# A change to a kernel

A Trainium2 kernel in Tile for eight cores. Each change is traced through the code before it is run; then its result is given, and at the end why.

## The inputs

From the reference program:

~~~python
D_MODEL = 1024
BATCH = 1
SEQ = 512
DEPTH = 2
GRID_W = 64
CTX_LEN = 256
HEAD_DIM = 64
GQA_Q_HEADS = 8
GQA_KV_HEADS = 2
GQA_GROUP = GQA_Q_HEADS // GQA_KV_HEADS
DIFF_HEADS = 4
DIFF_V_DIM = 2 * HEAD_DIM
CONV_CH = 512
CONV_WIDTH = 31
D_FF = -(-8 * D_MODEL // (3 * 256)) * 256
Q_BLOCK = 128
ROPE_THETA = 10000.0
EPS = 1e-6
ATTN_SCALE = HEAD_DIM ** -0.5
GQA_Q_W = GQA_Q_HEADS * HEAD_DIM
GQA_KV_W = GQA_KV_HEADS * HEAD_DIM
DIFF_QK_W = DIFF_HEADS * 2 * HEAD_DIM
DIFF_V_W = DIFF_HEADS * DIFF_V_DIM
CONV_IN_W = 2 * CONV_CH
IN_WIDTHS = (GQA_Q_W, GQA_KV_W, GQA_KV_W, DIFF_QK_W, DIFF_QK_W, DIFF_V_W, CONV_IN_W)
D_IN = sum(IN_WIDTHS)
IN_OFFSETS = tuple(int(v) for v in np.cumsum(IN_WIDTHS)[:-1])
N_BRANCH = 3
kernel_name = "hybrid_gqa_diffattn_conformer_prefix_dit"
~~~

The reference program's inputs, by name, type and shape, before any split over the cores:

~~~text
x: bfloat16 [1, 512, 1024]
c: bfloat16 [1, 1024]
ctx: bfloat16 [1, 256, 1024]
c_ctx: bfloat16 [1024]
w_mod: bfloat16 [2, 1024, 6144]
b_mod: bfloat16 [2, 6144]
g_norm1: bfloat16 [2, 1024]
w_in: bfloat16 [2, 1024, 3328]
w_gate: bfloat16 [2, 1024, 3072]
b_gate: bfloat16 [2, 3072]
g_q_gqa: bfloat16 [2, 64]
g_k_gqa: bfloat16 [2, 64]
g_q_diff: bfloat16 [2, 64]
g_k_diff: bfloat16 [2, 64]
lambda_q1: bfloat16 [2, 64]
lambda_k1: bfloat16 [2, 64]
lambda_q2: bfloat16 [2, 64]
lambda_k2: bfloat16 [2, 64]
g_subln: bfloat16 [2, 128]
w_dw: bfloat16 [2, 31, 512]
b_dw: bfloat16 [2, 512]
g_conv_ln: bfloat16 [2, 512]
b_conv_ln: bfloat16 [2, 512]
w_a: bfloat16 [2, 512, 1024]
w_b: bfloat16 [2, 512, 1024]
w_c: bfloat16 [2, 512, 1024]
w_out: bfloat16 [2, 1024, 1024]
g_norm2: bfloat16 [2, 1024]
w_ffn_in: bfloat16 [2, 1024, 5632]
w_ffn_out: bfloat16 [2, 2816, 1024]
~~~

## The kernel

This version passes the check below. Parts that the changes do not touch are left out, as marked.

~~~python
import math
import ml_dtypes
import numpy as np
from concourse import bass, mybir
AF = mybir.ActivationFunctionType
ALU = mybir.AluOpType
AX = mybir.AxisListType
BF = mybir.dt.bfloat16
F32 = mybir.dt.float32
I32 = mybir.dt.int32
FR = mybir.dt.float32r
G8 = [list(range(8))]
# ... lines 13 to 15 left out
NT = 768
CT = 256
# ... lines 18 to 46 left out
class Kernel:
    def __init__(self, tc, ins, outs):
        self.tc, self.nc, self.ins, self.out = tc, tc.nc, ins, outs[0]
        self.cm = None
        self.recent = []
    def open_block(self, name, sems, bufs, skip=0):
# ... lines 53 to 55 left out
        self.cm = self.tc.collective(
            replica_groups=G8, shared_outs=[t[:] for t in self.r.values()], sems=sems + skip, stream=name
        )
        self.cc = self.cm.__enter__()
        self.free = list(self.cc.sems)[skip:]
# ... lines 61 to 63 left out
    def send(self, *transfers):
        sem = self.free.pop(0)
# ... lines 66 to 69 left out
    def load(self, out, in_, pace=None):
        nc = self.nc
        if pace is not None:
            if len(self.recent) >= pace:
                nc.sync.keepalive_nop([nc.sync.lower_ap(self.recent[-pace])])
            self.recent.append(out)
        nc.sync.dma_start(out=out, in_=in_)
    def fence(self, ap):
        self.nc.sync.keepalive_nop([self.nc.sync.lower_ap(ap)])
    def psA(self):
        return self.pA.tile([128, 2, 512], F32, name="psA", tag="A")
    def psS(self):
        return self.pS.tile([128, 512], F32, name="psS", tag="S")
    def psT(self):
        return self.pS.tile([128, 1024], BF, name="psT", tag="S")
    def rsqrt(self, v, n, eps):
        y = self.sb.tile([128, n], F32, name="rs_y", tag=f"rs_y{n}", bufs=3)
        x = self.sb.tile([128, n], F32, name="rs_x", tag=f"rs_x{n}", bufs=3)
        self.nc.gpsimd.tensor_scalar(out=x[:], in0=v, scalar1=eps, scalar2=None, op0=ALU.add)
        self.nc.gpsimd.tensor_tensor(out=y[:], in0=x[:], in1=self.mhalf[:, 0:n], op=ALU.pow)
# ... lines 90 to 125 stand in the diff
                self.ffn_phase(1)
    def open_b0(self):
        sb = self.sb
        b = {f"sr{c}": (sb, [128, 8, 2], F32, {"tag": f"sr{c}"}) for c in range(3)}
        b.update({f"hT{c}": (self.ph, [128, 8, CT], FR, {}) for c in range(3)})
        self.open_block("b0", 6, b, skip=40)
    def open_attn(self, l):
        sb = self.sb
        lat = l == 1
        chunks = (1, 2) if lat else (0, 1, 2)
        b = {}
        if not lat:
            b["csr0"] = (sb, [128, 8, 4], F32, {"tag": "csr0"})
        b["csr1"] = (sb, [128, 8, 8], F32, {"tag": "csr1"})
        for c in chunks:
            b[f"og{c}"] = (sb, [128, 4, CT], BF, {"tag": f"og{c}"})
            b[f"od{c}"] = (sb, [128, 8, 128], BF, {"tag": f"od{c}"})
            b[f"oc{c}"] = (sb, [128, 4, CT], BF, {"tag": f"oc{c}"})
        self.open_block(f"at{l}", (len(chunks) * 3 + (1 if lat else 2)), b)
    def open_ffn(self, l):
        sb, ph = self.sb, self.ph
        chunks = (1, 2) if l else (0, 1, 2)
        b = {}
        for c in chunks:
            b[f"m{c}"] = (ph, [128, 8, CT], BF, {"tag": f"hT{c}_0"})
            b[f"sr{c}"] = (sb, [128, 8, 2], F32, {"tag": f"sr{c}"})
            b[f"h{c}"] = (ph, [128, 8, CT], BF, {"tag": f"hT{c}_1"})
        for c in chunks[:2]:
            b[f"f{c}"] = (ph, [128, 8, 2, CT], BF, {"tag": "hr", "bufs": 2})
            b[f"fb{c}"] = (ph, [128, 6, CT], BF, {"tag": "hrb", "bufs": 2})
        n = len(chunks) * 3 + 2
# ... lines 157 to 161 left out
    def open_next(self):
        sb, ph = self.sb, self.ph
        b = {"f2": (ph, [128, 8, 2, CT], BF, {"tag": "hr", "bufs": 2}), "fb2": (ph, [128, 6, CT], BF, {"tag": "hrb", "bufs": 2})}
        for c in range(3):
            b[f"sr{c}"] = (sb, [128, 8, 2], F32, {"tag": f"sr{c}"})
            b[f"hT{c}"] = (ph, [128, 8, CT], BF, {"tag": f"hT{c}_0"})
        self.open_block("nx", 7, b)
    def setup(self):
        nc, sb, ins = self.nc, self.sb, self.ins
# ... lines 171 to 177 left out
        W = self.W = [{}, {}]
# ... lines 179 to 183 left out
        cin = self.ph.tile([16, 128], BF, name="cin")
        load(cin[0:8, :], ins["c"][0].rearrange("(k p) -> k p", p=128))
        load(cin[8:16, :], ins["c_ctx"].rearrange("(k p) -> k p", p=128))
# ... lines 187 to 192 left out
        self.wmod(0, [0, 1])
# ... lines 194 to 198 left out
        self.onesr = sb.tile([128, 128], FR, name="onesr")
        nc.vector.tensor_copy(self.onesr[:], onesf[:, 64:192])
        self.half = sb.tile([128, 2, 128], FR, name="half")
        nc.vector.tensor_copy(self.half[:, 1], onesf[:, 0:128])
        nc.vector.memset(onesf[:, 0:64], 1.0)
        nc.vector.memset(onesf[:, 128:192], 0.0)
        nc.vector.tensor_copy(self.half[:, 0], onesf[:, 64:192])
# ... lines 206 to 213 left out
        nc.scalar.activation(out=cth[:], in_=cin[:], func=AF.Tanh, scale=0.5)
        nc.vector.scalar_tensor_tensor(out=cth[:], in0=cth[:], scalar=1.0, in1=cin[:], op0=ALU.add, op1=ALU.mult)
# ... lines 216 to 228 left out
        self.vec = sb.tile([128, 90], F32, name="vec")
        nc.vector.tensor_copy(self.vec[:, 0:16], pv[:, 0:16])
        self.xf = sb.tile([128, NT], F32, name="xf")
        for c in range(3):
            px = self.psT()
            for b in range(2):
                nc.tensor.transpose(px[:, b * 128 : (b + 1) * 128], xin[:, 2 * c + b, :], self.idb[:])
            nc.vector.tensor_copy(self.xf[:, c * CT : (c + 1) * CT], px[:, 0:CT])
        self.mod = [sb.tile([128, 6, 2], F32, name=f"mod{l}") for l in range(2)]
        self.aa = [sb.tile([128, 2, 2], F32, name=f"aa{l}") for l in range(2)]
        self.gtm = [sb.tile([128, 2, 2], F32, name=f"gtm{l}") for l in range(2)]
    def setup2(self):
# ... lines 241 to 247 stand in the diff
            cs = slice(64 * h, 64 * h + 64)
            load(vrow2[6:8, cs], ins["b_dw"][:, :])
            load(vrow2[8:10, cs], ins["g_conv_ln"][:, :])
            load(vrow2[10:12, cs], ins["b_conv_ln"][:, :])
            load(vrow2[12:74, cs], ins["w_dw"].rearrange("l t c -> (l t) c"))
        gsub = self.ph.tile([128, 2, 128], BF, name="gsub")
        load(gsub[:], ins["g_subln"][:, :].partition_broadcast(128))
        lamt = self.ph.tile([128, 4, 2, 64], BF, name="lamt")
        for i, nm in enumerate(("lambda_q1", "lambda_k1", "lambda_q2", "lambda_k2")):
            load(lamt[:, i], ins[nm][:, :].partition_broadcast(128))
        self.idr = sb.tile([128, 128], FR, name="idr")
        nc.vector.tensor_copy(self.idr[:], self.idf[:])
        self.k0 = sb.tile([64, NT], FR, name="k0")
        self.q0 = sb.tile([64, NT], FR, name="q0")
        self.kd = sb.tile([128, NT], FR, name="kd")
        self.qd = sb.tile([128, 384], FR, name="qd")
# ... lines 264 to 272 left out
        nc.vector.tensor_copy(self.vec[:, 16:90], pv[:, 0:74])
        wh = sb.tile([128, 62], F32, name="wh")
        nc.vector.tensor_scalar_mul(out=wh[:], in0=self.vec[:, 28:90], scalar1=0.5)
        id2 = sb.tile([128, 64], F32, name="id2")
        nc.vector.tensor_tensor(out=id2[:], in0=self.idf[:, 0:64], in1=self.idf[:, 64:128], op=ALU.add)
        self.wh, self.id2 = wh, id2
        self.hb = sb.tile([128, 6], F32, name="hb")
        nc.vector.tensor_scalar_mul(out=self.hb[:], in0=self.vec[:, 16:22], scalar1=0.5)
        self.lnh = sb.tile([128, 4], F32, name="lnh")
        nc.vector.tensor_scalar_mul(out=self.lnh[:], in0=self.vec[:, 24:28], scalar1=0.5)
        self.gsubs, self.nlam = [], []
        for l in range(2):
# ... lines 285 to 287 left out
            self.gsubs.append(gsl)
# ... lines 289 to 292 left out
            nc.vector.tensor_reduce(out=ld[:], in_=lp[:], axis=AX.X, op=ALU.add)
# ... lines 294 to 296 left out
            nc.vector.tensor_scalar(out=nl[:], in0=nl[:], scalar1=-lam_init, scalar2=None, op0=ALU.add)
            self.nlam.append(nl)
        self.wd = [self.build_wd(0)]
    def wmod(self, l, qs):
        W = self.W[l].setdefault("mod", {})
        src = self.ins["w_mod"][l].rearrange("(k p) (q n) -> q p k n", p=128, q=6)
        for q in qs:
            W[q] = self.ph.tile([128, 8, 128], BF, name=f"wmod{l}_{q}", tag="wst", bufs=4 if l == 0 and q < 2 else 3)
            self.load(W[q][:], src[q][:, :, bass.ds(self.spid * 128, 128)], pace=3)
# ... lines 306 to 322 left out
    def weights0(self):
        nc, w, ph = self.nc, self.W[0], self.ph
        w["qkv"] = ph.tile([128, 8, 448], FR, name="wqkv0")
        w["dq"] = ph.tile([128, 8, 128], FR, name="wdq0")
        w["cv"] = ph.tile([128, 8, 128], FR, name="wcv0")
        w["g"] = ph.tile([128, 3, 8, 128], FR, name="wg0")
        c = self.win_cols(0)
        def via(dst, *srcs):
            st = ph.tile([128, 8, 128], BF, name="wst", tag="wst", bufs=4)
            o = 0
            for s in srcs:
                n = s.shape[-1]
                self.load(st[:, :, o : o + n], s, pace=3)
                o += n
            nc.scalar.copy(dst, st[:, :, 0:o])
        q = w["qkv"]
        via(q[:, :, 0:128], c["gq"], c["gk"])
        via(q[:, :, 128:256], c["dk"])
        via(w["dq"][:], c["dq"])
        via(q[:, :, 256:320], c["gv"])
        via(q[:, :, 320:448], c["dv"])
        self.later = lambda: (
            via(w["cv"][:], c["ca"], c["cg"]),
            [via(w["g"][:, i], s) for i, s in enumerate(self.gate_cols(0))],
        )
    def weights1(self):
        w, ph = self.W[1], self.ph
        w["qkv"] = ph.tile([128, 8, 448], BF, name="wqkv1")
        w["dq"] = ph.tile([128, 8, 128], BF, name="wdq1")
        w["cv"] = ph.tile([128, 8, 128], BF, name="wcv1")
        w["g"] = ph.tile([128, 3, 8, 128], BF, name="wg1")
        c = self.win_cols(1)
        o = 0
        for nm in ("gq", "gk", "dk", "gv", "dv"):
            n = c[nm].shape[-1]
            self.load(w["qkv"][:, :, o : o + n], c[nm], pace=3)
            o += n
        self.load(w["dq"][:], c["dq"], pace=3)
        self.load(w["cv"][:, :, 0:64], c["ca"], pace=3)
        self.load(w["cv"][:, :, 64:128], c["cg"], pace=3)
        for i, s in enumerate(self.gate_cols(1)):
            self.load(w["g"][:, i], s, pace=3)
    def weights2(self, l):
        w, ins = self.W[l], self.ins
# ... lines 367 to 376 left out
    def weights3(self, l):
        w, ins = self.W[l], self.ins
        fin = ins["w_ffn_in"][l].rearrange("(k p) n -> p k n", p=128)
        w["fi"] = self.ph.tile([128, 8, 2, FS], BF, name=f"wfi{l}", tag="wfi")
        self.load(w["fi"][:, :, 0, :], fin[:, :, bass.ds(self.spid * FS, FS)], pace=3)
        self.load(w["fi"][:, :, 1, :], fin[:, :, bass.ds(self.spid * FS + FF, FS)], pace=3)
        w["fo"] = self.ph.tile([128, 8, 2, 128], BF, name=f"wfo{l}", tag="wfo")
        w["fo2"] = self.ph.tile([128, 6, 128], BF, name=f"wfo2{l}", tag="wfo2")
        srci = ins["w_ffn_out"][l].rearrange("(R i) n -> i R n", R=8)
        for k in range(2):
            self.load(w["fo"][:, :, k, :], srci[k * 128 : (k + 1) * 128], pace=3)
        srcr = ins["w_ffn_out"][l].rearrange("(R i) n -> R i n", R=8)
        for a in range(6):
# ... lines 390 to 397 stand in the diff
            self.load(gb[:, i], self.ins[nm][l : l + 1, :].partition_broadcast(128))
        self.load(rt, self.rope_d.rearrange("(b p) n -> p b n", p=128))
        src = self.rope_d.rearrange("(c r p) n -> p c r n", r=2, p=128)
        for c in range(2):
            self.load(rtd[:, c : c + 1, :], src[:, c, bass.ds(self.spid % 2, 1), :])
        gs, gsw = gg[:, 0], gg[:, 1]
        for i in range(4):
            nc.vector.tensor_scalar_mul(out=gs[:, i], in0=gb[:, i], scalar1=0.125 if i in (0, 3) else 1.0)
        gv = gs.rearrange("p i (a h f) -> p (i a) h f", h=2, f=16)
        gw = gsw.rearrange("p i (a h f) -> p (i a) h f", h=2, f=16)
        for h in range(2):
            nc.vector.tensor_copy(gw[:, :, h, :], gv[:, :, 1 - h, :])
        CG = sb.tile([128, 2, 10, 64], F32, name=f"CG{l}", tag="CG")
# ... lines 411 to 417 stand in the diff
                for hd, ty in enumerate(tys):
                    nc.vector.tensor_tensor(
                        out=Tv[:, :, hd, :], in0=tab, in1=g[:, ty, :].unsqueeze(1).to_broadcast([128, 2, 64]), op=ALU.mult
                    )
                nc.vector.tensor_tensor(
                    out=T[:, c, 8:10, :],
                    in0=rtd[:, c, o : o + 64].unsqueeze(1).to_broadcast([128, 2, 64]),
# ... lines 425 to 430 stand in the diff
        nc.vector.tensor_copy(GC[:, 8:10, :], gs[:, 3, :].unsqueeze(1).to_broadcast([128, 2, 64]))
        self.CG, self.SG, self.GC = CG, SG, GC
    def build_wd(self, l):
        wd = self.sb.tile([128, 31, 64], BF, name=f"wd{l}", tag="wd")
        self.nc.vector.tensor_tensor(
            out=wd[:],
            in0=self.id2[:].unsqueeze(1).to_broadcast([128, 31, 64]),
            in1=self.wh[:, l * 31 : (l + 1) * 31].unsqueeze(2).to_broadcast([128, 31, 64]),
            op=ALU.mult,
        )
        return wd
    def mods(self, l, qs):
        nc = self.nc
        q0, n = qs[0], len(qs)
        pm = self.psS()
        for i, q in enumerate(qs):
            for k in range(8):
                nc.tensor.matmul(
                    pm[:, 4 * i : 4 * i + 4], lhsT=self.W[l]["mod"][q][:, k, :], rhs=self.cT[:, k, :], start=(k == 0), stop=(k == 7)
                )
        m = self.mod[l]
        mv = m[:, q0 : q0 + n, :]
        pv = pm[:, 0 : 4 * n].rearrange("p (q v s) -> p q v s", v=2, s=2)
        nc.vector.tensor_tensor(
            out=mv, in0=pv[:, :, 0, :], in1=self.vec[:, l * 6 + q0 : l * 6 + q0 + n].unsqueeze(2).to_broadcast([128, n, 2]), op=ALU.add
        )
        nc.vector.tensor_tensor(out=mv, in0=pv[:, :, 1, :], in1=mv, op=ALU.add)
        if 1 in qs:
            self.scale_col(l, 0)
        if 4 in qs:
            self.scale_col(l, 1)
        if 5 in qs:
            for i, q in ((0, 2), (1, 5)):
                nc.vector.tensor_scalar_mul(out=self.gtm[l][:, i, :], in0=m[:, q, :], scalar1=0.5)
    def scale_col(self, l, i):
        nc = self.nc
        nc.vector.tensor_scalar(
# ... lines 468 to 470 left out
            scalar2=self.vec[:, 12 + 2 * i + l : 13 + 2 * i + l],
            op0=ALU.add,
            op1=ALU.mult,
        )
    def norm_a(self, i, c, key):
        nc, sb = self.nc, self.sb
        xs = self.xf[:, c * CT : (c + 1) * CT]
        sq = sb.tile([128, CT], BF, name="sq", tag="sq", bufs=2)
        nc.scalar.activation(out=sq[:], in_=xs, func=AF.Square, scale=1.0 / 32)
        ps = self.psS()
        for b in range(2):
            nc.tensor.matmul(ps[:, b : b + 1], lhsT=sq[:, b * 128 : (b + 1) * 128], rhs=self.onesb[:], start=True, stop=True)
        st = sb.tile([128, 2], F32, name="st", tag="st", bufs=3)
        nc.vector.tensor_copy(st[:], ps[:, 0:2])
        self.send((self.r[key][:], st[:], "R p f -> S p R f", None))
    def norm_b(self, l, i, c, key, dst):
        nc, sb = self.nc, self.sb
        s = 1 if c == 0 else 0
        xs = self.xf[:, c * CT : (c + 1) * CT]
        ss = sb.tile([128, 2], F32, name="ss", tag="ss", bufs=3)
        nc.vector.tensor_reduce(out=ss[:], in_=self.r[key][:].rearrange("p r b -> p b r"), axis=AX.X, op=ALU.add)
        rs = self.rsqrt(ss[:], 2, EPS)
        dg = sb.tile([128, 2, 128], FR, name="dg", tag="dg", bufs=2)
        for b in range(2):
            nc.vector.tensor_scalar(out=dg[:, b], in0=self.idf[:], scalar1=rs[:, b : b + 1], scalar2=None, op0=ALU.mult)
        pb = self.psS()
        nc.tensor.matmul(pb[:, 0:CT], lhsT=self.onesr[:], rhs=dg[:].rearrange("p b t -> p (b t)"), start=True, stop=True)
        hf = sb.tile([128, CT], F32, name="hf", tag="hf")
        nc.vector.scalar_tensor_tensor(
            out=hf[:], in0=xs, scalar=self.aa[l][:, i, s : s + 1], in1=pb[:, 0:CT], op0=ALU.mult, op1=ALU.mult
        )
        wide = l == 0 and i == 0
# ... lines 503 to 509 stand in the diff
            lt = lambda k: hT[:, k, b * 128 : (b + 1) * 128]
            for k in range(8):
                nc.tensor.matmul(
                    ps[:, 0, b * 256 : (b + 1) * 256], lhsT=lt(k), rhs=w["qkv"][:, k, 0:256], start=(k == 0), stop=(k == 7)
                )
            for k in range(8):
                nc.tensor.matmul(
                    ps[:, 1, 128 + b * 192 : 320 + b * 192], lhsT=lt(k), rhs=w["qkv"][:, k, 256:448], start=(k == 0), stop=(k == 7)
                )
        n = 8
        if queries:
            n = 10
            if l == 0:
                hq = ph.tile([128, 8, 128], FR, name="hq", tag="hq")
                nc.scalar.copy(hq[:], hT[:, :, bass.ds(self.apar * 128, 128)])
            for k in range(8):
                nc.tensor.matmul(
                    ps[:, 1, 0:128],
                    lhsT=hq[:, k, :] if l == 0 else hT[:, k, bass.ds(self.par * 128, 128)],
                    rhs=w["dq"][:, k, :],
# ... lines 530 to 535 stand in the diff
        sc = ph.tile([128, 3, 640], F32, name="sc", tag="hr", bufs=2)
        nc.scalar.activation(out=sc[:, 0, 0 : n * 64], in_=pq, func=AF.Square, scale=0.125)
        ss = sb.tile([128, n], F32, name="qss", tag=f"qss{n}", bufs=2)
        nc.vector.tensor_reduce(out=ss[:], in_=d3(sc[:, 0, 0 : n * 64]), axis=AX.X, op=ALU.add)
        rs = self.rsqrt(ss[:], n, EPS)
        xn = sc[:, 0, 0 : n * 64]
        nc.vector.tensor_tensor(out=d3(xn), in0=d3(pq), in1=rs[:].unsqueeze(2).to_broadcast([128, n, 64]), op=ALU.mult)
# ... lines 543 to 549 stand in the diff
        parts = [m1]
        if c:
            v = lambda a: a.rearrange("p (g h f) -> p g h f", h=2, f=16)
            sg = self.SG[:, c - 1].rearrange("p n d -> p (n d)")
            for h in range(2):
                nc.vector.tensor_tensor(
                    out=v(t2[:, 0 : n * 64])[:, :, h, :],
                    in0=v(xn)[:, :, 1 - h, :],
                    in1=v(sg[:, 0 : n * 64])[:, :, h, :],
# ... lines 559 to 564 stand in the diff
        for src, dst in blocks:
            for j, m in enumerate(parts):
                nc.tensor.matmul(
# ... lines 568 to 578 stand in the diff
        for k in range(8):
            nc.tensor.matmul(ps[:, 0:CT], lhsT=w["cv"][:, k, :], rhs=hT[:, k, :], start=(k == 0), stop=(k == 7))
        tg = sb.tile([64, CT], F32, name="cvt", tag="cvt")
        nc.scalar.activation(out=tg[:], in_=ps[64:128, 0:CT], func=AF.Tanh, scale=0.5)
        u = self.uc if c == 0 else self.ul
        o = 15 + (0 if c == 0 else (c - 1) * CT)
        for h in range(2):
            nc.vector.scalar_tensor_tensor(
                out=u[64 * h : 64 * h + 64, o : o + CT], in0=tg[:], scalar=1.0, in1=ps[0:64, 0:CT], op0=ALU.add, op1=ALU.mult
            )
    def conv_a(self, l, lat):
        nc, sb = self.nc, self.sb
        u = self.ul if lat else self.uc
# ... lines 592 to 598 stand in the diff
                if t >= 31:
# ... lines 600 to 614 stand in the diff
            for b in range(nb):
                o = (v * nb + b) * 2
                nc.tensor.matmul(pst[:, o : o + 2], lhsT=y[:, v, b * 128 : (b + 1) * 128], rhs=self.mask2[:], start=True, stop=True)
        n = 2 * nb
        st = sb.tile([128, 2 * n], F32, name="cst", tag="cst", bufs=2)
        nc.vector.tensor_scalar_mul(out=st[:], in0=pst[:, 0 : 2 * n], scalar1=1.0 / 512)
        self.send((self.r[f"csr{int(lat)}"][:], st[:], "R p f -> S p R f", None))
        return y
    def conv_b(self, l, lat, y):
        nc, sb = self.nc, self.sb
        hs = 256 if lat else 128
        nb = hs // 128
        n = 2 * nb
        sr = self.r[f"csr{int(lat)}"]
        ss = sb.tile([128, 2, n], F32, name="css", tag="css", bufs=2)
        nc.vector.tensor_reduce(
            out=ss[:].rearrange("p v n -> p (v n)"), in_=sr[:].rearrange("p r n -> p n r"), axis=AX.X, op=ALU.add
        )
        var = sb.tile([128, n], F32, name="cvar", tag="cvar", bufs=2)
        nc.vector.tensor_tensor(out=var[:], in0=ss[:, 0], in1=ss[:, 0], op=ALU.mult)
        nc.vector.tensor_tensor(out=var[:], in0=ss[:, 1], in1=var[:], op=ALU.subtract)
        nc.vector.tensor_scalar(out=var[:], in0=var[:], scalar1=0.0, scalar2=None, op0=ALU.max)
# ... lines 637 to 643 stand in the diff
                nc.vector.tensor_scalar(out=dg[:, (j % 2) * nb + j // 2], in0=self.idf[:], scalar1=sc[:, j : j + 1], scalar2=None, op0=ALU.mult)
            for h in range(2):
                nc.tensor.matmul(
                    pb[:, v, 0:hs],
                    lhsT=self.half[:, h],
                    rhs=dg[:, h * nb : (h + 1) * nb].rearrange("p b t -> p (b t)"),
                    start=(h == 0),
                    stop=(h == 1),
                )
        z = sb.tile([128, hs], F32, name="cz", tag="cz")
        nc.vector.tensor_tensor(out=z[:], in0=y[:, 0], in1=pb[:, 0, 0:hs], op=ALU.mult)
        nc.vector.tensor_tensor(out=z[:], in0=z[:], in1=pb[:, 1, 0:hs], op=ALU.subtract)
        nc.vector.tensor_scalar(
            out=z[:], in0=z[:], scalar1=self.lnh[:, l : l + 1], scalar2=self.lnh[:, 2 + l : 3 + l], op0=ALU.mult, op1=ALU.add
        )
        th = sb.tile([128, hs], F32, name="cth2", tag="cth2")
        nc.scalar.activation(out=th[:], in_=z[:], func=AF.Tanh)
        o = sb.tile([128, hs], BF, name="co", tag="co", bufs=2)
        nc.vector.scalar_tensor_tensor(out=o[:], in0=th[:], scalar=1.0, in1=z[:], op0=ALU.add, op1=ALU.mult)
# ... lines 663 to 669 left out
    def score(self, q, k, nkey, p):
        nc, sb = self.nc, self.sb
        ps = self.psA()
        pf = ps[:].rearrange("p a b -> p (a b)")
# ... lines 674 to 679 left out
        nc.scalar.activation(out=p, in_=pf[:, 0:nkey], func=AF.Exp, bias=mx[:], accum_out=sm[:])
# ... lines 681 to 683 left out
    def flip(self, p, nk):
        nc, sb = self.nc, self.sb
# ... lines 686 to 691 left out
        nc.scalar.copy(pT[:, h : 2 * h], pt[:, h : 2 * h])
        return pT
    def gqa_a(self, l, c, b):
        nc, sb = self.nc, self.sb
# ... lines 696 to 698 left out
        r = self.score(self.q0[:, t0 : t0 + 128], self.k0, n, p[:, 0:n])
        nc.vector.tensor_scalar(out=p[:, 0:n], in0=p[:, 0:n], scalar1=r[:], scalar2=None, op0=ALU.mult)
        return p
    def gqa_b(self, l, c, b, p):
        nc, sb = self.nc, self.sb
        nk = 2 if c == 0 else 6
        pT = self.flip(p, nk)
        if b == 0:
            self.pog = self.psS()
# ... lines 708 to 710 left out
        if b == 1:
            ogs = sb.tile([64, CT], BF, name="ogs", tag="ogs", bufs=2)
            nc.scalar.copy(ogs[:], self.pog[0:64, 0:CT])
            self.send((self.r[f"og{c}"][:], ogs[:], "R (a b) f -> S (R b) a f", {"a": 4}))
    def diff_a(self, l, c):
        nc, sb = self.nc, self.sb
# ... lines 717 to 719 left out
        for m in range(2):
            rows = slice(64 * m, 64 * m + 64)
            r.append(self.score(self.qd[rows, c * 128 : (c + 1) * 128], self.kd[rows], n, pp[:, m, 0:n]))
# ... lines 723 to 725 left out
        nc.vector.scalar_tensor_tensor(
            out=p[:, 0:n], in0=pp[:, 0, 0:n], scalar=r[0][:], in1=pp[:, 1, 0:n], op0=ALU.mult, op1=ALU.add
        )
        return p
    def diff_b(self, l, c, p):
        nc, sb = self.nc, self.sb
        nk = 2 if c == 0 else 6
        pT = self.flip(p, nk)
        po = self.psS()
# ... lines 735 to 738 left out
        nc.scalar.activation(out=sq[:], in_=po[:, 0:128], func=AF.Square, scale=1.0 / math.sqrt(128.0), accum_out=ss[:])
        rs = self.rsqrt(ss[:], 1, EPS)
        db = sb.tile([128, 128], BF, name="db", tag="db", bufs=2)
        nc.vector.scalar_tensor_tensor(out=db[:], in0=po[:, 0:128], scalar=rs[:], in1=self.gsubs[l][:], op0=ALU.mult, op1=ALU.mult)
        pt = self.psT()
        nc.tensor.transpose(pt[:, 0:128], db[:], self.idb[:])
        ods = sb.tile([128, 128], BF, name="ods", tag="ods", bufs=2)
        nc.scalar.copy(ods[:], pt[:, 0:128])
        self.send((self.r[f"od{c}"][:], ods[:], "R p f -> S p R f", None))
    def attention(self, l):
        chunks = (1, 2) if l else (0, 1, 2)
        units = []
        for c in chunks:
# ... lines 752 to 780 stand in the diff
            ("w_a", self.ro[f"og{c}"][:]),
            ("w_b", self.ro[f"od{c}"][:].rearrange("p (h r) t -> p h (r t)", r=2)),
            ("w_c", self.ro[f"oc{c}"][:]),
        )
        for q, (nm, src) in enumerate(srcs):
            ps = self.psS()
            for k in range(4):
                nc.tensor.matmul(ps[:, 0:CT], lhsT=w[nm][:, k, :], rhs=src[:, k, :], start=(k == 0), stop=(k == 3))
            nc.vector.scalar_tensor_tensor(
                out=tg[:, q], in0=tg[:, q, :], scalar=1.0, in1=ps[:, 0:CT], op0=ALU.add, op1=ALU.mult
            )
        nc.vector.tensor_tensor(out=tg[:, 0], in0=tg[:, 0], in1=tg[:, 1], op=ALU.add)
        mg = sb.tile([128, CT], BF, name="mg", tag="mg", bufs=2)
        nc.vector.tensor_tensor(out=mg[:], in0=tg[:, 0], in1=tg[:, 2], op=ALU.add)
        self.send((self.r[f"m{c}"][:], mg[:], "R p f -> S p R f", None))
    def out_proj(self, l, c):
        nc, w = self.nc, self.W[l]
        mr = self.r[f"m{c}"]
        ps = self.psS()
        for k in range(8):
            nc.tensor.matmul(ps[:, 0:CT], lhsT=w["out"][:, k, :], rhs=mr[:, k, :], start=(k == 0), stop=(k == 7))
        self.residual(l, 0, c, ps)
        self.norm_a(1, c, f"sr{c}")
    def residual(self, l, i, c, ps):
# ... lines 805 to 807 left out
        nc.vector.scalar_tensor_tensor(
            out=xs, in0=ps[:, 0:CT], scalar=self.gtm[l][:, i, s : s + 1], in1=xs, op0=ALU.mult, op1=ALU.add
        )
    def ffn_in(self, l, c, hT):
        nc, sb, w = self.nc, self.sb, self.W[l]
        hid = sb.tile([128, 3, CT], BF, name="hid", tag="hid", bufs=2)
        for j in range(3):
            n = 128 if j < 2 else 96
            ps = self.psS()[:].rearrange("p (g t) -> p g t", g=2)
            for g in range(2):
                for k in range(8):
                    nc.tensor.matmul(
                        ps[0:n, g, :], lhsT=w["fi"][:, k, g, j * 128 : j * 128 + n], rhs=hT[:, k, :], start=(k == 0), stop=(k == 7)
                    )
            th = self.ph.tile([128, CT], F32, name="fth", tag="fth")
            nc.scalar.activation(out=th[0:n], in_=ps[0:n, 0, :], func=AF.Tanh, scale=0.5)
            s = self.ph.tile([128, CT], F32, name="fs", tag="fs", bufs=2)
            nc.vector.scalar_tensor_tensor(out=s[0:n], in0=th[0:n], scalar=1.0, in1=ps[0:n, 0, :], op0=ALU.add, op1=ALU.mult)
            nc.vector.tensor_tensor(out=hid[0:n, j], in0=s[0:n], in1=ps[0:n, 1, :], op=ALU.mult)
# ... lines 827 to 834 left out
    def ffn_out(self, l, c, hr, hr2):
        nc, w = self.nc, self.W[l]
        ps = self.psS()
        n = 0
        for r in range(8):
            for k in range(2):
                nc.tensor.matmul(ps[:, 0:CT], lhsT=w["fo"][:, r, k, :], rhs=hr[:, r, k, :], start=(n == 0), stop=False)
                n += 1
        for a in range(6):
            nc.tensor.matmul(ps[:, 0:CT], lhsT=w["fo2"][:, a, :], rhs=hr2[:, a, :], start=False, stop=(a == 5))
        self.residual(l, 1, c, ps)
    def finish(self, c):
        nc, sb = self.nc, self.sb
        xb = sb.tile([128, CT], BF, name="xb", tag="sq", bufs=2)
        nc.scalar.copy(xb[:], self.xf[:, c * CT : (c + 1) * CT])
        pt = self.psT()
        for b in range(2):
            nc.tensor.transpose(pt[:, b * 128 : (b + 1) * 128], xb[:, b * 128 : (b + 1) * 128], self.idb[:])
        xo = sb.tile([128, 2, 128], BF, name="xo", tag="mg", bufs=2)
        nc.vector.tensor_copy(xo[:].rearrange("p b f -> p (b f)"), pt[:, 0:CT])
        xr = self.r[f"x{c}"]
        self.send((xr[:], xo[:], "R p b f -> S p R b f", None))
        for b in range(2):
            t0 = (c - 1) * CT + b * 128
# ... lines 859 to 873 stand in the diff
        self.open_ffn(l)
        for c in chunks:
            self.merge(l, c)
# ... lines 877 to 882 stand in the diff
            self.weights2(1)
# ... lines 884 to 906 stand in the diff
~~~

## The check

Each version is built for the chip and then run in the instruction-level simulator with its race detector on. The run must end, and the outputs must be finite and agree with the reference within bounds. A version can fail by a data race, a semaphore race, a deadlock, NaN or inf, wrong values, a read of memory that it has not written, or a refusal by the build. The simulator fills memory that was never written with NaN and refuses most reads of bytes that still belong to an earlier tile. Tile gives a tile its slot at its first write; tiles of one tag take their slots in the order in which the code first writes them, while other ready work may be reordered; a deadlock over slots is found when the kernel is built.

## Change 1, to the kernel above

~~~diff
--- before.py
+++ after.py
@@ -90,36 +90,33 @@
         return y
     def run(self):
         tc = self.tc
-        E = mybir.EngineType
         with (
             tc.sbuf_pool(name="sb", bufs=1) as self.sb,
             tc.psum_pool(name="pA", bufs=2) as self.pA,
             tc.psum_pool(name="pS", bufs=4) as self.pS,
-            tc.manual_schedule(engines={E.Pool, E.SP}),
+            tc.manual_schedule(),
         ):
             with tc.sbuf_pool(name="p0", bufs=1) as self.ph:
-                with tc.manual_schedule():
-                    self.setup()
-                    self.open_b0()
-                    for c in range(3):
-                        self.norm_a(0, c, f"sr{c}")
-                    self.mods(0, [0, 1])
-                    self.weights0()
-                    for c in range(3):
-                        self.norm_b(0, 0, c, f"sr{c}", f"hT{c}")
+                self.setup()
+                self.open_b0()
+                for c in range(3):
+                    self.norm_a(0, c, f"sr{c}")
+                self.mods(0, [0, 1])
+                self.weights0()
+                for c in range(3):
+                    self.norm_b(0, 0, c, f"sr{c}", f"hT{c}")
                 self.setup2()
                 self.project(0)
-                self.fence(self.hlast)
+                self.attention(0)
             with tc.sbuf_pool(name="p1", bufs=1, reuse_waits="tile") as self.ph:
                 self.recent = []
                 self.weights2(0)
                 self.wmod(0, [2, 3, 4, 5])
                 self.weights3(0)
+                self.wmod(1, range(6))
+                self.weights1()
                 self.mods(0, [2, 3])
                 self.mods(0, [4, 5])
-                self.wmod(1, range(6))
-                self.weights1()
-                self.attention(0)
                 self.ffn_phase(0)
                 self.project(1)
                 self.attention(1)
@@ -241,7 +238,7 @@
         nc, sb, ins = self.nc, self.sb, self.ins
         pid = self.spid
         load = self.load
-        self.tables(0)
+        list(self.tables(0))
         vrow2 = self.ph.tile([74, 128], BF, name="vrow2")
         load(vrow2[0:6, :], ins["b_gate"].rearrange("l (q n) -> (l q) n", q=3)[:, bass.ds(pid * 128, 128)])
         for h in range(2):
@@ -390,8 +387,8 @@
             self.load(w["fo2"][:, a, :], srcr[:, 256 + a * 16 : 272 + a * 16, :], pace=3)
     def tables(self, l):
         nc, sb, ph = self.nc, self.sb, self.ph
-        rr = ph.tile([128, 6, 128], F32, name="rr", tag="hrb", bufs=2)
-        gg = ph.tile([128, 2, 4, 64], F32, name="gg", tag="hrb", bufs=2)
+        rr = ph.tile([128, 6, 128], F32, name="rr", tag="mm", bufs=2)
+        gg = ph.tile([128, 2, 4, 64], F32, name="gg", tag="mm", bufs=2)
         gb = ph.tile([128, 4, 64], BF, name="gb", tag="gb")
         rt, rtd = rr[:, 0:4, :], rr[:, 4:6, :]
         for i, nm in enumerate(("g_q_gqa", "g_k_gqa", "g_k_diff", "g_q_diff")):
@@ -411,7 +408,7 @@
         SG = sb.tile([128, 2, 10, 64], F32, name=f"SG{l}", tag="SG")
         GC = sb.tile([128, 10, 64], F32, name=f"GC{l}", tag="GC")
         tys = (0, 1, 2, 2)
-        for T, o, g in ((CG, 0, gs), (SG, 64, gsw)):
+        def half(T, o, g):
             for c in range(2):
                 tab = rt[:, 2 * c : 2 * c + 2, o : o + 64]
                 Tv = T[:, c, 0:8, :].rearrange("p (b h) d -> p b h d", b=2)
@@ -425,6 +422,8 @@
                     in1=g[:, 3, :].unsqueeze(1).to_broadcast([128, 2, 64]),
                     op=ALU.mult,
                 )
+        yield half(CG, 0, gs)
+        yield half(SG, 64, gsw)
         Gv = GC[:, 0:8, :].rearrange("p (b h) d -> p b h d", b=2)
         for hd, ty in enumerate(tys):
             nc.vector.tensor_copy(Gv[:, :, hd, :], gs[:, ty, :].unsqueeze(1).to_broadcast([128, 2, 64]))
@@ -503,7 +502,7 @@
         ho = sb.tile([128, CT], FR if wide else BF, name="ho", tag="ho", bufs=2)
         nc.vector.tensor_scalar(out=ho[:], in0=hf[:], scalar1=self.mod[l][:, 3 * i, s : s + 1], scalar2=None, op0=ALU.add)
         self.send((self.r[dst][:], ho[:], "R p f -> S p R f", None))
-    def qkv(self, l, c, hT, queries):
+    def qkv_mm(self, l, c, hT, queries):
         nc, sb, ph, w = self.nc, self.sb, self.ph, self.W[l]
         ps = self.psA()
         for b in range(2):
@@ -530,6 +529,9 @@
                     start=(k == 0),
                     stop=(k == 7),
                 )
+        return ps, n
+    def qkv_post(self, l, c, ps, n):
+        nc, sb, ph = self.nc, self.sb, self.ph
         pf = ps[:].rearrange("p a b -> p (a b)")
         pq = pf[:, 0 : n * 64]
         d3 = lambda a: a.rearrange("p (n d) -> p n d", d=64)
@@ -543,7 +545,7 @@
         pv = ps[:, 1, 128:512].rearrange("p (b v) -> p b v", b=2)
         nc.scalar.copy(self.vg[:, 2 * c : 2 * c + 2, 0:64], pv[:, :, 0:64])
         nc.scalar.copy(self.vd[:, 2 * c : 2 * c + 2, 0:128], pv[:, :, 64:192])
-        mm = ph.tile([128, 2, 640], FR, name="mm", tag="mm")
+        mm = ph.tile([128, 2, 640], FR, name="mm", tag="mm", bufs=2)
         m1, t2 = mm[:, 0], mm[:, 1]
         tab = self.GC[:] if c == 0 else self.CG[:, c - 1]
         nc.vector.tensor_tensor(out=d3(m1[:, 0 : n * 64]), in0=d3(xn), in1=tab[:, 0:n, :], op=ALU.mult)
@@ -559,6 +561,9 @@
                     op=ALU.mult,
                 )
             parts.append(t2)
+        return parts
+    def qkv_tr(self, l, c, parts, queries):
+        nc = self.nc
         pt = self.psA()
         blocks = [(0, 0), (256, 128), (128, 256), (384, 384)] + ([(512, 512)] if queries else [])
         ptf = pt[:].rearrange("p a b -> p (a b)")
@@ -568,11 +573,11 @@
                     ptf[:, dst : dst + 128], lhsT=m[:, src : src + 128], rhs=self.idr[:], start=(j == 0), stop=(j == len(parts) - 1)
                 )
         tok = slice(c * CT, (c + 1) * CT)
-        nc.vector.tensor_copy(self.kd[:, tok], ptf[:, 256:512])
+        nc.scalar.copy(self.kd[:, tok], ptf[:, 256:512])
         nc.scalar.copy(self.k0[:, tok], ptf[64:128, 0:256])
         if queries:
             nc.scalar.copy(self.qd[:, c * 128 : (c + 1) * 128], ptf[:, 512:640])
-            nc.vector.tensor_copy(self.q0[:, tok], ptf[0:64, 0:256])
+            nc.scalar.copy(self.q0[:, tok], ptf[0:64, 0:256])
     def conv_in(self, l, c, hT):
         nc, sb, w = self.nc, self.sb, self.W[l]
         ps = self.psS()
@@ -592,7 +597,7 @@
         hs = 256 if lat else 128
         nb = hs // 128
         wd = self.wd[l]
-        ps = self.psA()
+        ps = [self.psS(), self.psS()]
         for tt in range(16):
             for r in range(2):
                 t = 2 * tt + r
@@ -600,15 +605,15 @@
                     continue
                 for h in range(2):
                     nc.tensor.matmul(
-                        ps[64 * h : 64 * h + 64, r, 0:hs],
+                        ps[r][64 * h : 64 * h + 64, 0:hs],
                         lhsT=wd[64 * r : 64 * r + 64, t, :],
                         rhs=u[64 * r : 64 * r + 64, h * hs + t : h * hs + t + hs],
                         start=(tt == 0),
                         stop=(t >= 29),
                     )
         y = sb.tile([128, 2, hs], F32, name="cy", tag=f"cy{int(lat)}")
-        nc.scalar.activation(out=y[:, 0], in_=ps[:, 0, 0:hs], func=AF.Identity, bias=self.vec[:, 22 + l : 23 + l])
-        nc.vector.tensor_tensor(out=y[:, 0], in0=y[:, 0], in1=ps[:, 1, 0:hs], op=ALU.add)
+        nc.scalar.activation(out=y[:, 0], in_=ps[0][:, 0:hs], func=AF.Identity, bias=self.vec[:, 22 + l : 23 + l])
+        nc.vector.tensor_tensor(out=y[:, 0], in0=y[:, 0], in1=ps[1][:, 0:hs], op=ALU.add)
         nc.scalar.activation(out=y[:, 1], in_=y[:, 0], func=AF.Square)
         pst = self.psS()
         for v in range(2):
@@ -637,7 +642,7 @@
         rs = self.rsqrt(var[:], n, EPS)
         rm = sb.tile([128, n], F32, name="crm", tag="crm", bufs=2)
         nc.vector.tensor_tensor(out=rm[:], in0=ss[:, 0], in1=rs[:], op=ALU.mult)
-        pb = self.psA()
+        pb = self.psS()[:].rearrange("p (v t) -> p v t", v=2)
         for v, sc in enumerate((rs, rm)):
             dg = sb.tile([128, 4, 128], FR, name="cdg", tag="cdg")
             for j in range(n):
@@ -752,29 +757,33 @@
             for b in range(2):
                 units.append((lambda c=c, b=b: self.gqa_a(l, c, b), lambda p, c=c, b=b: self.gqa_b(l, c, b, p)))
             units.append((lambda c=c: self.diff_a(l, c), lambda p, c=c: self.diff_b(l, c, p)))
-        self.open_attn(l)
-        y0 = None if l else self.conv_a(l, False)
-        y1 = self.conv_a(l, True)
+        fill = [f for f in self.fillers]
+        late = []
         p = units[0][0]()
         for i, u in enumerate(units):
             nxt = units[i + 1][0]() if i + 1 < len(units) else None
+            if i == 0:
+                late.append(lambda y=self.conv_a(l, True): self.conv_b(l, True, y))
+                if not l:
+                    late.insert(0, lambda: self.conv_b(l, False, self.y0))
+            elif fill and c:
+                fill.pop(0)()
             u[1](p)
             p = nxt
-            if i == 2:
-                if not l:
-                    self.conv_b(l, False, y0)
-                self.conv_b(l, True, y1)
-    def gates(self, l, c, hT):
-        nc, sb, w = self.nc, self.sb, self.W[l]
-        tg = sb.tile([128, 3, CT], F32, name=f"tg{c}", tag=f"tg{c}")
-        for q in range(3):
-            ps = self.psS()
-            for k in range(8):
-                nc.tensor.matmul(ps[:, 0:CT], lhsT=w["g"][:, q, k, :], rhs=hT[:, k, :], start=(k == 0), stop=(k == 7))
-            nc.scalar.activation(
-                out=tg[:, q, :], in_=ps[:, 0:CT], func=AF.Tanh, scale=0.5, bias=self.hb[:, l * 3 + q : l * 3 + q + 1]
-            )
-        return tg
+            if i >= 2 and late:
+                late.pop(0)()
+        for f in fill:
+            f()
+    def gate(self, l, c, q, hT):
+        nc, w = self.nc, self.W[l]
+        if q == 0:
+            self.tg[c] = self.sb.tile([128, 3, CT], F32, name=f"tg{c}", tag=f"tg{c}")
+        ps = self.psS()
+        for k in range(8):
+            nc.tensor.matmul(ps[:, 0:CT], lhsT=w["g"][:, q, k, :], rhs=hT[:, k, :], start=(k == 0), stop=(k == 7))
+        nc.scalar.activation(
+            out=self.tg[c][:, q, :], in_=ps[:, 0:CT], func=AF.Tanh, scale=0.5, bias=self.hb[:, l * 3 + q : l * 3 + q + 1]
+        )
     def merge(self, l, c):
         nc, sb, w, tg = self.nc, self.sb, self.W[l], self.tg[c]
         srcs = (
@@ -859,15 +868,39 @@
             nc.sync.dma_start(out=self.out[0, t0 : t0 + 128, :].rearrange("p (r f) -> p r f", r=8), in_=xr[:, :, b, :])
     def project(self, l):
         hT = {c: self.r[f"hT{c}"] for c in range(3)}
-        self.hlast = hT[2][:]
+        self.tg = {}
         if l == 0:
             self.later()
-        for c in range(3):
-            skip = l == 1 and c == 0
-            self.qkv(l, c, hT[c], not skip)
-            if not skip:
-                self.conv_in(l, c, hT[c])
-        self.tg = {c: self.gates(l, c, hT[c]) for c in ((1, 2) if l else (0, 1, 2))}
+        q = lambda c: not (l == 1 and c == 0)
+        post = {}
+        def mm(c):
+            ps, n = self.qkv_mm(l, c, hT[c], q(c))
+            post[c] = self.qkv_post(l, c, ps, n)
+        tr = lambda c: self.qkv_tr(l, c, post[c], q(c))
+        cin = lambda c: self.conv_in(l, c, hT[c])
+        gate = lambda c, i: self.gate(l, c, i, hT[c])
+        mm(0)
+        mm(1)
+        if l == 0:
+            cin(0)
+        tr(0)
+        cin(1)
+        gate(1 if l else 0, 0)
+        tr(1)
+        mm(2)
+        self.open_attn(l)
+        if l == 0:
+            gate(0, 1)
+            gate(0, 2)
+            cin(2)
+            self.y0 = self.conv_a(l, False)
+        else:
+            gate(1, 1)
+            gate(1, 2)
+            cin(2)
+        tr(2)
+        rest = [(2, i) for i in range(3)] if l else [(c, i) for c in (1, 2) for i in range(3)]
+        self.fillers = [lambda c=c, i=i: gate(c, i) for c, i in rest]
     def ffn_phase(self, l):
         chunks = (1, 2) if l else (0, 1, 2)
         self.ro = self.r
@@ -877,6 +910,7 @@
         if l == 0:
             self.mods(1, [0, 1, 2])
             self.mods(1, [3, 4, 5])
+            self.wd.append(self.build_wd(1))
         for c in chunks:
             self.out_proj(l, c)
         if l == 0:
@@ -884,23 +918,26 @@
         hid, f = {}, {}
         for c in chunks:
             self.norm_b(l, 1, c, f"sr{c}", f"h{c}")
+        tab = self.tables(1) if l == 0 else iter(())
         for c in chunks:
             hid[c] = self.ffn_in(l, c, self.r[f"h{c}"])
             if c == 2 and l == 0:
                 self.open_next()
             f[c] = self.ffn_send(c, hid[c])
-        if l == 0:
-            self.tables(1)
-            self.wd.append(self.build_wd(1))
+            if c < 2:
+                next(tab, None)
         for c in chunks:
             self.ffn_out(l, c, *f[c])
             if l == 0:
                 self.norm_a(0, c, f"sr{c}")
+                if c == 1:
+                    self.norm_b(1, 0, 0, "sr0", "hT0")
             else:
                 self.finish(c)
         if l == 0:
             self.weights3(1)
-            for c in chunks:
+            for c in (1, 2):
                 self.norm_b(1, 0, c, f"sr{c}", f"hT{c}")
+            list(tab)
         else:
             self.close_block()
~~~

### Trace

1. Hunks in order.
- `run`: every engine is now in `manual_schedule()`. `attention(0)` moves into pool p0, `fence(self.hlast)` goes, and `wmod(1)` and `weights1` precede `mods(0, ...)`.
- `setup2`/`tables`: `tables` is a generator, and `rr` and `gg` move from tag `hrb` to tag `mm`.
- `qkv` splits into `qkv_mm`, `qkv_post`, `qkv_tr`. Tag `mm` gets two slots, and the `kd` and `q0` copies go to the Scalar engine.
- `conv_a`: two `psS` tiles replace one `psA`. `conv_b`: `pb` is one `psS` bank viewed as [128, 2, 256].
- `attention`: fillers and `late` are interleaved. `gates` becomes `gate`, one q at a time.
- `project`: new order, with `open_attn` inside it.
- `ffn_phase`: `build_wd(1)` is earlier, `tables(1)` is spread out, and `norm_b(1, 0, 0)` is earlier.

2. Can SP lock up on tag `wst` (three slots in p1)? SP order is `weights2(0)`, wmod0 q2, q3, q4, q5, `weights3(0)`, wmod1 q0 to q5, `weights1`. q5 needs q2's slot, freed by `mods(0,[2,3])` on PE, which needs only q2 and q3. wmod1 q0 takes q3's slot; q1 and q2 need q4 and q5 freed by `mods(0,[4,5])`. wmod1 q3 needs q0 freed by `mods(1,[0,1,2])`, after the merges. The merges need `weights2(0)`, which is first on SP. Moving `mods` in the text leaves the SP sequence as it was, and PE keeps its own order. With per-engine order there is no cycle. An all-engine manual schedule that placed instructions in one global order would stall at q5. No printed line shows such a rule, and the old version already put q5 before `mods` with SP manual.

3. Does the lost fence leave p1 loads free to overwrite p0? The p1 pool has `reuse_waits="tile"`, so its first writes wait on the p0 tiles below them. `attention(0)`, with its late reads of `hT` and `w["g"]`, is now traced inside p0, before those writes. Only the `fence` line in `run` read `hlast`.

4. `open_attn` now runs before several `hT` reads. Does `self.r` lose them? `hT = {c: self.r[f"hT{c}"] ...}` is taken at the top of `project`, and `cin`, `gate` and the fillers close over it. The tag `hT{c}_0` is next used by `open_ffn`, after attention. `og`, `od`, `oc` of at1 reuse slots last read by `merge(0)`, and `csr1` one last read by `conv_b(0)`, all earlier. Sends are 3+3+3+2=11 at l=0 against 9+2 semaphores, and 2*3+1=7 at l=1. What `open_block` does in lines 53 to 55 is left out.

5. Tag `mm`, two slots. In p0: `rr`, `gg`, then mm(0) and mm(1) after `list(self.tables(0))` has issued every reader. `tr(0)` and `tr(1)` read both, then mm(2) takes mm(0)'s slot and `tr(2)` reads it. In p1: `rr` and `gg` come in at ffn c=0, `gg` is held until `list(tab)`, and then project(1) starts. No writer precedes the readers it must wait for.

The generator: `next` at c=0 runs the loads and `half(CG...)`, `next` at c=1 runs `half(SG...)`, and `list(tab)` fills GC and sets `self.CG`, `self.SG`, `self.GC`. All of this is before `project(1)`. CG, SG and GC have one slot each; the l=0 readers are in project(0).

6. Space. p0 trades two `hrb` slots of 3072 for one more `mm` of 5120, a drop of 1024 bytes. p1 gains 5120; `hrb` keeps 3072 from `fb`. Too many tiles are in left-out lines to form the total.

7. PSUM. `psA` in project: mm(0), mm(1), then `tr(0)` takes the slot that `qkv_post(0)` has finished reading. `psS`: `conv_a` holds two plus `pst`, at i=0, before `gqa_b` first makes `pog`. At l=0, i=3: `pog`, then `conv_b` (1), the i=4 filler (1) and the i=4 flip, whose slot lines are left out, before `pog` is drained. One flip tile of nk*128=768 columns fits 1024, so four slots suffice.

8. Accumulation bits. In `conv_a`, r=0 and r=1 are different row tiles; the Trainium skill's PSUM page says such tiles must not write one bank at once. Here they have separate tiles, so separate banks. Halves h sit on different quadrants, so each `start=(tt == 0)` clears only its own. Stops fall at t=30 and t=29. In `conv_b`, v=0 finishes its two matmuls before v=1 starts in the same bank. The same page says a first matmul clears bits and not data, so v=0's sums survive. 2*256 fp32 is exactly 2 KiB.

9. Operands. `nc.scalar.copy(self.kd[:, tok], ptf[:, 256:512])` reads PSUM and writes SBUF, which the Scalar engine may do; the `q0` copy is the same form. Names: `qkv_post` uses `n`, `ps`, `sb`, `ph`, all bound; `qkv_tr` uses `nc`, `parts`, `queries`. `E` has no other printed use.

10. `attention` loops. The bare `c` in `elif fill and c` is 2 after the unit loop, hence true. l=0 has nine units and six fillers, popped at i=1 to 6. The lambda's default runs `conv_a(l, True)` at i=0, after `cin(1)` and `cin(2)`. `late` pops at i=2 (`y0`) and i=3. At l=1, six units and three fillers, with one `late` popped at i=2. Gates: l=0 does chunk 0 in `project` and 1, 2 as fillers; l=1 does chunk 1, then 2. Each q=0 precedes q=1, so `self.tg[c]` exists. The first chunk-1 score needs all 768 keys, and `tr(2)` ends `project`.

11. Can in-order PE meet the `hr` slots badly? `open_next` wants f0's slot, which `ffn_out(0)` frees later in the text. PE reaches `ffn_out(0)` after `ffn_in(2)`, which needs h2, sent in the earlier `norm_b` loop. f0 was sent before `open_next`. Vector meanwhile needs `rr` from SP; SP's earlier waits are on mods(1), merge and out_proj, all before. The chain has an end. The body of `ffn_send`, lines 827 to 834, is left out.

12. Early `norm_b(1, 0, 0, "sr0", "hT0")` at c=1: residual 0 and `norm_a(0, 0)` were issued at c=0, `self.r` is the nx block, and `mods(1)` is done. hT0 takes m0's slot, already read by `out_proj(0)`. The rest use `(1, 2)`, so 3+3 plus chunk 2's send make 7. Every core sends in the same order. `build_wd(1)` reuses the `wd` slot after `conv_a(0, True)`.

13. Weighing. No certain fault was met. The riskiest new access is the read of `hT` by gates and `conv_in` after `open_attn`; the captured `hT` dictionary and the later first write of its tags close it. What remains open is how full manual order treats slots freed by later text (steps 2 and 11), a possible deadlock, and below that the 5 KiB growth of p1. The forecast is a pass.

Verdict before the run: it passes the check (chance of passing: 73 in 100).

### Result

The version passed the check.

## Why change 1 passed

A near version deadlocked:

~~~text
concourse.bass_interp.DeadlockException: Deadlock detected!
Tile rr_1835 (needed by I-1842, InstDMACopy from kernel.py::76) is waiting for a slot of tag 'hrb' of pool 'p1' (bufs=2); all of that tag's slots are held by r_ff0_fb0_1498, r_ff0_fb1_1500.
Tile fth_1904 (needed by I-1905, InstActivation from kernel.py::832) is waiting for a slot of tag 'fth' (without tag= or offset=, a tile's tag is its name) of pool 'p1' (bufs=1); all of that tag's slots are held by fth_1882.
Tile psS_1967 (needed by I-1968, InstMatmult from kernel.py::828) is waiting for a slot of tag 'S' of pool 'pS' (bufs=4); all of that tag's slots are held by psS_1865, psS_1887, psS_1909, psS_1945.
[cut]
~~~

From that version to this one:

~~~diff
--- before.py
+++ after.py
@@ -388,6 +388,6 @@
     def tables(self, l):
         nc, sb, ph = self.nc, self.sb, self.ph
-        rr = ph.tile([128, 6, 128], F32, name="rr", tag="hrb", bufs=2)
-        gg = ph.tile([128, 2, 4, 64], F32, name="gg", tag="hrb", bufs=2)
+        rr = ph.tile([128, 6, 128], F32, name="rr", tag="mm", bufs=2)
+        gg = ph.tile([128, 2, 4, 64], F32, name="gg", tag="mm", bufs=2)
         gb = ph.tile([128, 4, 64], BF, name="gb", tag="gb")
         rt, rtd = rr[:, 0:4, :], rr[:, 4:6, :]
~~~

The place most likely to break is `next(tab, None)` inside the `ffn_in` loop, now that `tc.manual_schedule()` keeps every engine in code order. At c=0 it loads `rr`, and Vector must run `half(CG, 0, gs)` before any work of `ffn_in(1)`.

`rr = ph.tile([128, 6, 128], F32, name="rr", tag="mm", bufs=2)` keeps this safe. In p1 nothing has used tag `mm` yet, since project(0) drew its `mm` tiles from p0, so both slots are free.

The near version had `tag="hrb"`. Its message shows both slots held by `r_ff0_fb0_1498` and `r_ff0_fb1_1500`, which `ffn_out(0)` and `ffn_out(1)` release. The likely chain: Vector waits to write `gg`, which queues for `hrb` behind `rr`, so `fth_1882` is not read, Scalar waits for a `fth` slot, four `psS` tiles stay held, and PE cannot finish `ffn_in` to reach `ffn_out`. Tile found this while building, so no program existed.

In the passing kernel `tables(1)` also used `hrb`, but it followed all `ffn_in` calls, after `fb2`, and only Pool and SP were manual there, so PE and Vector could run `ffn_out` first.

The deciding rule is from the message and the code: under in-order engines a tile must not wait for a slot freed by later work of an engine that it blocks.

On a chip. No chip run of this version is shown, and a pass in the simulator leaves that open.

The trace in hindsight. The forecast was right. Steps 5 and 11 carried the outcome: step 5 puts `rr` and `gg` in tag `mm` with their readers ahead of project(1), and step 11 follows Vector's need for `rr` to an end. Neither says that `mm` is still unused in p1, nor that `hrb` is held there by `fb0` and `fb1`; step 13 names the `hT` reads as riskiest instead. The pass settles the slot doubt of steps 2 and 11 and the 5120-byte growth of p1 in step 6. Steps 4, 7 and 11 leaned in part on left-out lines, and said so.

To carry over. When tile loads move into a loop whose engines all keep code order, list which tiles hold the slots of the new tile's tag at that point, and check that none is released only by later work of an engine that the load holds up.
